# A change to a kernel

A Trainium2 kernel in Tile. Each change is traced through the code before it is run; then its result is given, and at the end why.

## The inputs

From the reference program:

~~~python
D_MODEL = 2048
BATCH = 1
SEQ = 256
DEPTH = 2
HEAD_DIM = 128
BR_WIDTH = 1024
N_BRANCH = 3
ROPE_THETA = 500000.0
ROPE_DIM = HEAD_DIM // 4
Q_BLOCK = 128
EPS = 1e-6
NEG_INF = -1e30
FORCE_SCORE = 1e6
DIFF_HEADS = BR_WIDTH // (2 * HEAD_DIM)
DIFF_NORM_EPS = 1e-5
NSA_HEADS = BR_WIDTH // HEAD_DIM
NSA_GROUPS = 2
NSA_REP = NSA_HEADS // NSA_GROUPS
CMP_LEN = 32
CMP_STRIDE = 16
SLC_LEN = 64
SLC_TOPK = 16
WINDOW = 512
SLC_Q_CHUNK = 64
SB_HEADS = BR_WIDTH // HEAD_DIM
NSA_KV = NSA_GROUPS * HEAD_DIM
IN_SPLITS = (
    2 * DIFF_HEADS * HEAD_DIM, 2 * DIFF_HEADS * HEAD_DIM, BR_WIDTH, BR_WIDTH,
    BR_WIDTH, NSA_KV, NSA_KV, NSA_KV, NSA_KV, NSA_KV, NSA_KV, 3 * NSA_HEADS, BR_WIDTH,
    BR_WIDTH, BR_WIDTH, BR_WIDTH, BR_WIDTH,
    N_BRANCH * D_MODEL,
)
N_IN = sum(IN_SPLITS)
kernel_name = "hybrid_diff_nsa_stickbreak_block"
_drawn_inputs = setup_inputs
def setup_inputs(seed: int = 0) -> dict:
    key = jax.random.key(seed)
    ks = jax.random.split(key, 20)
    f32 = jnp.float32
    def nrm(k, shape, s):
        return jax.random.normal(k, shape, f32) * s
    D = D_MODEL
    return {
        "x": nrm(ks[0], (BATCH, SEQ, D), 1.0),
        "c": nrm(ks[1], (BATCH, D), 1.0),
        "norm_pre_g": 1.0 + nrm(ks[2], (DEPTH, D), 0.05),
        "norm_post_g": 1.0 + nrm(ks[3], (DEPTH, D), 0.05),
        "w_ada": nrm(ks[4], (DEPTH, D, 3 * D), 0.5 * D ** -0.5),
        "b_ada": nrm(ks[5], (DEPTH, 3 * D), 0.01),
        "w_in": nrm(ks[6], (DEPTH, D, N_IN), D ** -0.5),
        "lambda_q1": nrm(ks[7], (DEPTH, HEAD_DIM), 0.1),
        "lambda_k1": nrm(ks[8], (DEPTH, HEAD_DIM), 0.1),
        "lambda_q2": nrm(ks[9], (DEPTH, HEAD_DIM), 0.1),
        "lambda_k2": nrm(ks[10], (DEPTH, HEAD_DIM), 0.1),
        "diff_norm_g": 1.0 + nrm(ks[11], (DEPTH, 2 * HEAD_DIM), 0.05),
        "cmp_pe_k": nrm(ks[12], (DEPTH, CMP_LEN, HEAD_DIM), 0.02),
        "cmp_w1_k": nrm(ks[13], (DEPTH, CMP_LEN * HEAD_DIM, HEAD_DIM), (CMP_LEN * HEAD_DIM) ** -0.5),
        "cmp_w2_k": nrm(ks[14], (DEPTH, HEAD_DIM, HEAD_DIM), HEAD_DIM ** -0.5),
        "cmp_pe_v": nrm(ks[15], (DEPTH, CMP_LEN, HEAD_DIM), 0.02),
        "cmp_w1_v": nrm(ks[16], (DEPTH, CMP_LEN * HEAD_DIM, HEAD_DIM), (CMP_LEN * HEAD_DIM) ** -0.5),
        "cmp_w2_v": nrm(ks[17], (DEPTH, HEAD_DIM, HEAD_DIM), HEAD_DIM ** -0.5),
        "w_branch": nrm(ks[18], (DEPTH, N_BRANCH, BR_WIDTH, D), BR_WIDTH ** -0.5),
        "w_out": nrm(ks[19], (DEPTH, D, D), D ** -0.5),
    }
def setup_inputs(seed=0):
    import zlib
    import numpy as np
    out = dict(_drawn_inputs(seed))
    spreads = {}
    factors = {'norm_post_g': 2.705,
     'b_ada': 3.169,
     'lambda_k1': 8.0,
     'lambda_q2': 3.947,
     'diff_norm_g': 3.988,
     'cmp_pe_k': 64.0,
     'cmp_pe_v': 32.617,
     'cmp_w1_k': 2.947,
     'cmp_w2_k': 2.901}
    for name, (base, spread) in spreads.items():
        noise = np.random.default_rng([zlib.crc32(name.encode()), seed]).standard_normal(out[name].shape)
        drawn = base * np.exp(spread * noise) if base else spread * noise
        out[name] = __import__('jax').numpy.asarray(drawn.astype(out[name].dtype))
    for name, factor in factors.items():
        out[name] = (out[name] * factor).astype(out[name].dtype)
    return out
~~~

## The kernel

This version passes the check below. Parts that the changes do not touch are left out, as marked.

~~~python
import math
from contextlib import ExitStack
import numpy as np
import concourse.bacc as bacc
import concourse.bass as bass
import concourse.tile as tile
from concourse import mybir
from concourse.masks import make_identity
F32 = mybir.dt.float32
F32R = mybir.dt.float32r
AF = mybir.ActivationFunctionType
OP = mybir.AluOpType
AX = mybir.AxisListType
P = 128
D = 2048
KD = D // P
S = 256
NT = S // P
DEPTH = 2
HD = 128
BW = 1024
KB = BW // P
# ... lines 23 to 30 left out
NW = 512
C_AQ, C_AK, C_AV, C_AZ = 0, 1024, 2048, 3072
C_NQ, C_NKV, C_NG, C_NZ = 4096, 5120, 6656, 6680
C_SQ, C_SK, C_SV, C_SZ = 7704, 8728, 9752, 10776
C_MG = 11800
# ... lines 36 to 66 left out
def body(ctx, tc, a, out):
# ... lines 68 to 70 left out
    wp = ep(tc.tile_pool(name="wp", bufs=1))
    big = ep(tc.tile_pool(name="big", bufs=1))
# ... lines 73 to 75 left out
    ps_mm = ep(tc.tile_pool(name="ps_mm", bufs=4, space=bass.MemoryType.PSUM))
    ps_at = ep(tc.tile_pool(name="ps_at", bufs=4, space=bass.MemoryType.PSUM))
    ep(tc.manual_schedule())
    def pbank():
        return ps_at.tile([P, NW], F32, tag="at", name="pbank")
    def mbank():
        return ps_mm.tile([P, NW], F32, tag="mm", name="mbank")
    def raw_tile():
        return wp.tile([P, 2 * NW], F32, tag="raw", name="raw", bufs=RAW_BUFS)
    def pj():
        return att.tile([P, NT, NW], F32, tag="pj", name="pj", bufs=5)
    def qk_tile():
        return att.tile([P, 4, S], F32, tag="qkT", name="qkT", bufs=3)
    def wk(n):
        return att.tile([P, NW], F32, tag="w", name="wk", bufs=WK_BUFS)[:, 0:n]
# ... lines 91 to 94 left out
    xs = big.tile([P, NT, D], F32, tag="mg", name="xs", bufs=1)
# ... lines 96 to 131 left out
    def vectors(l):
        n0, n1 = 64, 96
        pb = pbank()
# ... lines 135 to 140 left out
        if l == 0:
# ... lines 142 to 144 left out
            nc.vector.tensor_scalar(cT, th, 0.5, None, op0=OP.mult)
    def madd(acc, w, k, first):
        if first:
            nc.vector.tensor_scalar(acc, w, cT[:, k:k + 1], None, op0=OP.mult)
        else:
            nc.vector.scalar_tensor_tensor(acc, w, cT[:, k:k + 1], acc, op0=OP.mult, op1=OP.add)
    def colsum(pb, i, accs):
        for n, acc in enumerate(accs):
            nc.tensor.matmul(pb[:, i:i + 1], acc, ones[:, 0:1], start=(n == 0), stop=(n == len(accs) - 1))
    def finish_cols(l, third, dst, src, k0, n):
        vc = vcol[l]
        o = (V_BS, V_BC)[third] + k0
        nc.vector.tensor_add(dst[:, k0:k0 + n], src, vc[:, o:o + n])
        if third == 1:
            nc.vector.tensor_mul(dst[:, k0:k0 + n], dst[:, k0:k0 + n], vc[:, V_PG + k0:V_PG + k0 + n])
    def mod_cols(l):
        return [sm.tile([P, KD], F32, tag=f"col{l}{i}", name="col", bufs=1) for i in range(2)]
    def rms_rstd(ss, n, width, eps):
        ms = sm.tile([P, 8], F32, tag="ms", name="ms")
        nc.vector.tensor_scalar(ms[:, 0:n], ss, 1.0 / width, eps, op0=OP.mult, op1=OP.add)
# ... lines 165 to 167 left out
    def split(src, n, eng=None):
        wh = wp.tile([P, 2, NW], F32R, tag="wh", name="wh", bufs=4)
        wl = wp.tile([P, 2, NW], F32R, tag="wl", name="wl", bufs=4)
        nc.scalar.copy(wh[:, :, 0:n], src)
        (eng or nc.vector).tensor_tensor(wl[:, :, 0:n], src, wh[:, :, 0:n].bitcast(F32), op=OP.subtract)
        return wh, wl
    def mm3(o, hi, lo, wh, wl, first, last):
        nc.tensor.matmul(o, hi, wh, start=first, stop=False)
        nc.tensor.matmul(o, hi, wl, start=False, stop=False)
        nc.tensor.matmul(o, lo, wh, start=False, stop=last)
    class Sched:
        def __init__(self):
            self.tick_n = 0
            self.urgent = []
            self.lane = []
            self.last = {}
            self.bg = []
            self.bg_rate = 0.0
            self.bg_acc = 0.0
            self.width = 3
            self.gap = 2
        def add(self, g):
            self.lane.append(g)
            return g
# ... lines 192 to 199 left out
        def tick(self):
            self.tick_n += 1
            if self.urgent:
                self.urgent.pop(0)()
# ... lines 204 to 210 left out
        def step_bg(self):
            try:
                next(self.bg[0])
            except StopIteration:
                self.bg.pop(0)
                if self.bg:
                    self.step_bg()
        def flush_urgent(self):
            while self.urgent:
                self.urgent.pop(0)()
        def finish(self, gs):
            while any(g in self.lane for g in gs):
                for g in self.lane[:self.width]:
                    self.tick_n += 1
                    self.step(g)
        def flush_bg(self):
            while self.bg:
# ... lines 228 to 238 stand in the diff
            if i < n:
                j, h = halves[i]
                r = raw_tile().rearrange("p (k n) -> p k n", k=2)
                nc.sync.dma_start(r[:, :, 0:j.w], j.w_rows[:, 2 * h:2 * h + 2, j.c0:j.c0 + j.w])
                raws[i] = r
        def cast(i):
            if i < n:
                j, h = halves[i]
                casts[i] = split(raws.pop(i)[:, :, 0:j.w], j.w)
                load(i + RAW_AHEAD)
        for i in range(RAW_AHEAD):
            load(i)
        cast(0)
        pre()
        for i in range(1, L_CAST):
            cast(i)
# ... lines 255 to 261 stand in the diff
            sc.tick()
            wh, wl = casts.pop(i)
            w = j.w
            for t in range(NT):
# ... lines 266 to 272 stand in the diff
        c0 = third * D + j * NW
        wv = a["w_ada"][l].rearrange("(k p) n -> p k n", p=P)
        nu = KD // 2
        acc = big.tile([P, NW], F32, tag="acc", name="acc", bufs=1)
        def load(u):
            w = raw_tile().rearrange("p (k n) -> p k n", k=2)
            nc.sync.dma_start(w, wv[:, 2 * u:2 * u + 2, c0:c0 + NW])
            return w
        nxt = load(0)
        yield
        for u in range(nu):
            w = nxt
            if u + 1 < nu:
                nxt = load(u + 1)
            for k in range(2):
                madd(acc, w[:, k], 2 * u + k, u == 0 and k == 0)
            yield
        done(acc)
        yield
    def bg_cols(l):
        cols = mod_cols(l)
        def done(acc, third, j):
            pb = pbank()
            for i in range(4):
                colsum(pb, i, [acc[:, i * P:(i + 1) * P]])
            finish_cols(l, third, cols[third], pb[:, 0:4], 4 * j, 4)
        for third in range(2):
# ... lines 300 to 308 stand in the diff
            pgb = wk(NW)
            nc.sync.dma_start(pgb, a["norm_post_g"][l:l + 1, sl].to_broadcast((P, NW)))
            pb = pbank()
            nc.tensor.matmul(pb, ones, acc, start=True, stop=True)
            nc.vector.tensor_add(gp[:, sl], pb, gb)
# ... lines 314 to 320 stand in the diff
        return rms_rstd(ss, 1, D, EPS)
    def norm_x(xs, t, ssx):
        H = D // 2
        for j in range(2):
            sq = raw_tile()
            nc.scalar.activation(sq, xs[:, t, j * H:(j + 1) * H], AF.Square, accum_out=ssx[:, 2 * t + j:2 * t + j + 1])
        rstd = x_rstd(ssx, t)
        for j in range(2):
            nc.vector.tensor_scalar(xs[:, t, j * H:(j + 1) * H], xs[:, t, j * H:(j + 1) * H], rstd[:, 0:1], None,
                                    op0=OP.mult)
    def h_chunks(xn, k2, hh, hl, shift, scale):
        pb = pbank()
        for j in range(2):
            for t in range(NT):
                nc.tensor.transpose(pb[:, (2 * j + t) * P:(2 * j + t + 1) * P],
                                    xn[:, t, (2 * k2 + j) * P:(2 * k2 + j + 1) * P], ident)
        hf = wk(NW)
        for j in range(2):
            k = 2 * k2 + j
            sl = slice(j * S, (j + 1) * S)
            if j == 0:
                nc.vector.tensor_scalar(hf[:, sl], pb[:, sl], scale[:, k:k + 1], shift[:, k:k + 1],
                                        op0=OP.mult, op1=OP.add)
            else:
                nc.scalar.activation(hf[:, sl], pb[:, sl], AF.Identity, scale=scale[:, k:k + 1],
                                     bias=shift[:, k:k + 1])
        dh = hh[:, 2 * k2:2 * k2 + 2].rearrange("p k s -> p (k s)")
        dl = hl[:, 2 * k2:2 * k2 + 2].rearrange("p k s -> p (k s)")
        nc.scalar.copy(dh, hf)
        nc.vector.tensor_sub(dl, hf, dh.bitcast(F32))
    def evac(ps, dst, c0=0, w=NW):
        def f():
            for t in range(NT):
                nc.scalar.copy(dst[:, t, 0:w], ps[t][:, c0:c0 + w])
        return f
    def gate_evac(ps, dst, off, w, src_off=0):
        ths = []
        def f():
            for t in range(NT):
                th = wk(NW)
                nc.scalar.activation(th[:, 0:w], ps[t][:, src_off:src_off + w], AF.Tanh, scale=0.5)
                ths.append(th)
        def g():
            for t in range(NT):
                src = ps[t][:, src_off:src_off + w]
                nc.vector.scalar_tensor_tensor(dst[:, t, off:off + w], ths[t][:, 0:w], 1.0, src,
                                               op0=OP.add, op1=OP.mult)
        return [f, g]
    def rope(x, nh):
        for t in range(NT):
            v = x[:, t].rearrange("p (h d) -> p h d", d=HD)[:, 0:nh, 0:ROPE_DIM]
            sw = v.rearrange("p h (two f) -> p h two f", two=2)[:, :, ::-1, :]
            c = cosT[:, t].unsqueeze(1).to_broadcast((P, nh, ROPE_DIM))
            s = sinT[:, t].rearrange("p (two f) -> p two f", two=2).unsqueeze(1).to_broadcast((P, nh, 2, 16))
            tmp = sm.tile([P, 4, ROPE_DIM], F32, tag="ropet", name="ropet", bufs=2)
            nc.vector.tensor_mul(tmp[:, 0:nh].rearrange("p h (two f) -> p h two f", two=2), sw, s)
            nc.vector.tensor_mul(v, v, c)
            nc.vector.tensor_add(v, v, tmp[:, 0:nh])
    def post_T(x, nh, key, st):
        if nh:
            rope(x, nh)
            yield
        dst = st[key] = qk_tile()
        for t in range(NT):
            pb = pbank()
            for j in range(4):
                nc.tensor.transpose(pb[:, j * P:(j + 1) * P], x[:, t, j * P:(j + 1) * P], ident)
            nc.scalar.copy(dst[:, :, t * P:(t + 1) * P], pb.rearrange("p (j q) -> p j q", j=4))
            if t == NT - 1:
                st["ok"].add(key)
            yield
# ... lines 392 to 394 left out
    def y_tiles():
        yh = big.tile([P, 4, S], F32R, tag="yh", name="yh", bufs=2)
        yl = big.tile([P, 4, S], F32R, tag="yl", name="yl", bufs=2)
        return yh, yl
    def y_split(dh, dl, src):
        nc.scalar.mul(dh, src, 0.5)
        nc.vector.scalar_tensor_tensor(dl, src, 0.5, dh.bitcast(F32), op0=OP.mult, op1=OP.subtract)
# ... lines 402 to 419 left out
        for c, (lo, hi) in enumerate(((0, 128), (128, 256), (256, 512), (512, 768))):
# ... lines 421 to 424 left out
        pb = pbank()
# ... lines 426 to 430 left out
    def diff_head(hh, st, hf, zg, neglam, yt):
# ... lines 432 to 478 left out
        pb = pbank()
# ... lines 480 to 485 left out
    def stick_head(r, st, hf, yt):
        yield from need(st, f"cq{hf}", f"ck{hf}")
        qT, kT, v, zs = (st[f"c{n}{hf}"] for n in "qkvz")
        pb = pbank()
        nc.tensor.matmul(pb[:, 0:128], qT[:, r, 0:128], kT[:, r, 0:128], start=True, stop=True)
        nc.tensor.matmul(pb[:, 128:384], qT[:, r, 128:256], kT[:, r, 0:256], start=True, stop=True)
        sg = wk(384)
        nc.scalar.activation(sg, pb[:, 0:384], AF.Tanh, scale=0.5 * SCALE)
        yield
        nc.vector.scalar_tensor_tensor(sg, sg, 1.0, halfm, op0=OP.add, op1=OP.mult)
        un = wk(384)
        nc.vector.tensor_scalar(un, sg, -1.0, 1.0, op0=OP.mult, op1=OP.add)
        ib = wk(386)
        nc.gpsimd.memset(ib[:, 128:129], 1.0)
        nc.gpsimd.memset(ib[:, 385:386], 1.0)
        for (u0, w, i0) in ((0, 128, 0), (128, 256, 129)):
            u = un[:, u0:u0 + w][:, ::-1]
            on = ones[:, 0:1].to_broadcast((P, w))
            nc.vector.tensor_tensor_scan(ib[:, i0:i0 + w][:, ::-1], u, on, 1.0, op0=OP.mult, op1=OP.mult)
        for (u0, w, i0) in ((0, 128, 0), (128, 256, 129)):
            nc.vector.tensor_mul(sg[:, u0:u0 + w], sg[:, u0:u0 + w], ib[:, i0 + 1:i0 + w + 1])
        yield
        aT = transpose_to(sg, 3)
        yield
        po = pbank()
        vr = v[:, :, r * P:(r + 1) * P]
        nc.tensor.matmul(po[:, 0:128], aT[:, 0:128], vr[:, 0], start=True, stop=True)
        nc.tensor.matmul(po[:, 128:256], aT[:, 128:256], vr[:, 0], start=True, stop=False)
        nc.tensor.matmul(po[:, 128:256], aT[:, 256:384], vr[:, 1], start=False, stop=True)
        y = wk(256)
        nc.vector.tensor_mul(y.rearrange("p (t d) -> p t d", t=2), po[:, 0:256].rearrange("p (t d) -> p t d", t=2),
                             zs[:, :, r * P:(r + 1) * P])
        yield
        pb = pbank()
        for t in range(NT):
            nc.tensor.transpose(pb[:, t * P:(t + 1) * P], y[:, t * P:(t + 1) * P], ident)
        y_split(yt[0][:, r], yt[1][:, r], pb[:, 0:S])
    def compress(l, srcT, pe0, w1, w2, out):
        w2t = att.tile([P, P], F32, tag="w2t", name="w2t", bufs=2)
        nc.sync.dma_start(w2t, a[w2][l])
        wv = a[w1][l].rearrange("(c p) n -> p c n", p=P)
# ... lines 527 to 567 left out
    def nsa_post_kv(kv, st, b):
        rope(kv, 2)
        yield
        if b == 0:
            st["kwsT"] = qk_tile().rearrange("p (g b) s -> p g b s", g=2)
        kwsT = st["kwsT"]
        for t in range(NT):
            pb = pbank()
            for g in range(2):
                nc.tensor.transpose(pb[:, g * P:(g + 1) * P], kv[:, t, g * P:(g + 1) * P], ident)
            nc.scalar.copy(kwsT[:, :, b, t * P:(t + 1) * P],
                           pb[:, 0:2 * P].rearrange("p (g q) -> p g q", g=2))
        st["ok"].add(f"kw{b}")
        yield
    def nsa_cmp(g, st, po):
# ... lines 583 to 611 left out
        nc.vector.tensor_tensor(ecf, ecf, mx.unsqueeze(2).to_broadcast((P, 8, N_CMP)), op=OP.subtract)
# ... lines 613 to 616 left out
        nc.vector.tensor_reduce(sums, ecf, axis=AX.X, op=OP.add)
# ... lines 618 to 622 left out
        nc.vector.tensor_tensor(ecf, ecf, rc.unsqueeze(2).to_broadcast((P, 8, N_CMP)), op=OP.mult)
        for t in range(NT):
            nc.vector.tensor_mul(pc_pad[:, t, :, 0:N_CMP], ec[:, t],
                                 c01[:, t, 0:N_CMP].unsqueeze(1).to_broadcast((P, 4, N_CMP)))
# ... lines 627 to 629 left out
        for t in range(NT):
            po.append(pbank())
# ... lines 632 to 634 left out
    def nsa_head(g, r, st, po):
# ... lines 636 to 651 left out
        for c, (lo, hi) in enumerate([(0, 128), (128, 256), (256, 512), (512, 768)]):
            nc.vector.tensor_scalar(e[:, lo:hi], e[:, lo:hi], gr[:, c:c + 1], None, op0=OP.mult)
# ... lines 654 to 659 left out
        rs = slice(r * P, (r + 1) * P)
# ... lines 661 to 668 left out
    def nsa_out(po, st, g, yt, heads):
        while any(h in sc.lane for h in heads) or f"bzr{g}" not in st:
# ... lines 671 to 673 left out
        for t in range(NT):
            y = wk(NW)
            nc.vector.tensor_mul(y, po[t], zs[:, t])
            ys.append(y)
        yield
        for t in range(NT):
            pb = pbank()
            for j in range(4):
                nc.tensor.transpose(pb[:, j * P:(j + 1) * P], ys[t][:, j * P:(j + 1) * P], ident)
            tsl = slice(t * P, (t + 1) * P)
            y_split(yt[0][:, :, tsl], yt[1][:, :, tsl], pb.rearrange("p (j q) -> p j q", j=4))
            yield
    def lam_scalar(l):
        lt = vcol[l][:, V_LQ:V_LQ + 4]
        lp = sm.tile([P, 2], F32, tag="lp", name="lp", bufs=2)
        nc.vector.tensor_mul(lp, lt[:, 0:2], lt[:, 2:4])
        pb = pbank()
        nc.tensor.matmul(pb[:, 0:2], ones, lp, start=True, stop=True)
        le = sm.tile([P, 2], F32, tag="le", name="le", bufs=2)
        nc.scalar.activation(le, pb[:, 0:2], AF.Exp)
        li = 0.8 - 0.6 * math.exp(-0.3 * l)
        nl = sm.tile([P, 1], F32, tag="neglam", name="neglam", bufs=2)
        nc.vector.tensor_sub(nl, le[:, 1:2], le[:, 0:1])
        nc.vector.tensor_scalar(nl, nl, -li, None, op0=OP.add)
        dg = sm.tile([P, 2 * HD], F32, tag="dg", name="dg", bufs=DEPTH)
# ... lines 699 to 767 stand in the diff
        started = {}
        def begin():
            st["hh"] = big.tile([P, KD, S], F32R, tag="hh", name="hh", bufs=1)
            st["hl"] = big.tile([P, KD, S], F32R, tag="hl", name="hl", bufs=1)
            if l > 0:
                for k2 in range(KD // 2):
# ... lines 774 to 780 stand in the diff
        def h_act(k, t):
            tsl = slice(t * P, (t + 1) * P)
# ... lines 783 to 789 stand in the diff
                before = begin
            jobs.append(Job(w_in, c0, KD, w, h_act, before, done))
        jobs_begun = []
# ... lines 793 to 817 stand in the diff
        def merged_T(j):
            if j == 0:
                st["mh"] = big.tile([P, KD, S], F32R, tag="hh", name="mh", bufs=1)
                st["ml"] = big.tile([P, KD, S], F32R, tag="hl", name="ml", bufs=1)
            for k2 in (2 * j, 2 * j + 1):
                yield
                pb = pbank()
                for i in range(2):
                    for t in range(NT):
                        nc.tensor.transpose(pb[:, (2 * i + t) * P:(2 * i + t + 1) * P],
                                            st["merged"][:, t, (2 * k2 + i) * P:(2 * k2 + i + 1) * P], ident)
                dh = st["mh"][:, 2 * k2:2 * k2 + 2].rearrange("p k s -> p (k s)")
                dl = st["ml"][:, 2 * k2:2 * k2 + 2].rearrange("p k s -> p (k s)")
                y_split(dh, dl, pb)
        def branch_merge(br, yts, tasks):
# ... lines 833 to 839 stand in the diff
                        nc.scalar.activation(sg[:, t], ps[t], AF.Tanh, scale=0.5)
                sc.urgent.append(f)
            def y_done(ps, j):
                def f():
# ... lines 844 to 853 stand in the diff
                sc.urgent.append(f)
# ... lines 855 to 904 stand in the diff
            def chain():
                yield from need(st, "kcT")
                dst = st["kcT"]
                yield from compress(l, dst[:, 0:2], V_LQ + 32, "cmp_w1_k", "cmp_w2_k", st["bk"])
                yield from nsa_kcmp(st["bk"], kcmpT)
# ... lines 910 to 916 stand in the diff
            x = pj()
            v = att.tile([P, NT, 2 * P], F32, tag="vkv", name="vkv", bufs=2)
            st["vsw"].append(v)
            ek, ev = evac(ps, x, 0, 2 * P), evac(ps, v, 2 * P, 2 * P)
# ... lines 921 to 928 stand in the diff
        def launch_b(g):
            yt = y_tiles()
            st[f"yb{g}"] = yt
            po = []
            cm = sc.add(nsa_cmp(g, st, po))
            heads = [sc.add(nsa_head(g, r, st, po)) for r in range(4)]
            fin = sc.add(nsa_out(po, st, g, yt, [cm] + heads))
            st[f"tb{g}"] = [cm] + heads + [fin]
        w1 = (NGATE + NW) // 2
        def gz1(ps):
            gs = sm.tile([P, NT, NGATE], F32, tag="gs", name="gs", bufs=1)
            st["gs"] = gs
            st["bz0"] = pj()
            def f():
                for t in range(NT):
                    nc.scalar.activation(gs[:, t], ps[t][:, 0:NGATE], AF.Tanh, scale=0.5)
                nc.vector.tensor_scalar(gs, gs, 0.5, 0.5, op0=OP.mult, op1=OP.add)
            sc.urgent.append(f)
            sc.urgent.extend(gate_evac(ps, st["bz0"], 0, w1 - NGATE, NGATE))
        def gz2(ps):
            sc.urgent.extend(gate_evac(ps, st["bz0"], w1 - NGATE, w1))
            sc.urgent.append(lambda: (st.update(bzr0=1), launch_b(0)))
        proj_T(C_NQ, "bq0", 4)
        hjob(C_NG, gz1, w1)
# ... lines 953 to 959 stand in the diff
                    sc.flush_urgent()
                sc.finish([st["tm"][k // 4]])
            tsl = slice(t * P, (t + 1) * P)
            return st["mh"][:, k, tsl], st["ml"][:, k, tsl]
        def wout_before():
            sc.flush_bg()
            st["ssq"] = sm.tile([P, NT, D // NW], F32, tag="ssq", name="ssq", bufs=1)
            st["xo"] = []
            for t in range(NT):
                for j in range(2):
                    x = pj().rearrange("p t n -> p (t n)")
                    nc.sync.dma_start(x, x_dram[l][t][:, j * 1024:(j + 1) * 1024])
                    st["xo"].append(x)
        def o_done(ps, j):
            def f():
                if j == 0:
                    st["oo"] = big.tile([P, NT, D], F32, tag="mg", name="oo", bufs=1)
                sl = slice(j * NW, (j + 1) * NW)
                for t in range(NT):
                    nc.scalar.activation(st["oo"][:, t, sl], ps[t], AF.Square, accum_out=st["ssq"][:, t, j:j + 1])
                    nc.vector.tensor_mul(st["oo"][:, t, sl], ps[t], st["gp"][:, sl])
            sc.urgent.append(f)
        wo = a["w_out"][l].rearrange("(k p) n -> p k n", p=P)
        for j in range(D // NW):
            jobs.append(Job(wo, j * NW, KD, NW, m_act, wout_before if j == 0 else None,
                            lambda ps, j=j: o_done(ps, j)))
        def end():
            sc.flush_urgent()
            oo = st["oo"]
            rs = []
            for t in range(NT):
                ss = sm.tile([P, 1], F32, tag="sso", name="sso")
                nc.vector.tensor_reduce(ss, st["ssq"][:, t], axis=AX.X, op=OP.add)
                rstd = rms_rstd(ss, 1, D, EPS)
                rs.append(rstd)
            H = D // 2
            ssx = sm.tile([P, 2 * NT], F32, tag="ssx", name="ssx", bufs=1)
            for t in range(NT):
                for j in range(2):
                    sl = slice(j * H, (j + 1) * H)
                    nc.vector.scalar_tensor_tensor(oo[:, t, sl], oo[:, t, sl], rs[t][:, 0:1], st["xo"][2 * t + j],
                                                   op0=OP.mult, op1=OP.add)
                    nc.sync.dma_start(x_dram[l + 1][t][:, sl], oo[:, t, sl])
                    if l + 1 < DEPTH:
                        sq = raw_tile()
                        nc.scalar.activation(sq, oo[:, t, sl], AF.Square, accum_out=ssx[:, 2 * t + j:2 * t + j + 1])
            if l + 1 < DEPTH:
                for t in range(NT):
                    rstd = x_rstd(ssx, t)
                    for j in range(2):
                        v = oo[:, t, j * H:(j + 1) * H]
                        if t == 0:
                            nc.vector.tensor_scalar(v, v, rstd[:, 0:1], None, op0=OP.mult)
                        else:
                            nc.scalar.mul(v, v, rstd[:, 0:1])
            S_["xs"] = oo
            if l + 1 < DEPTH:
                S_["mcols"] = S_["ncols"]
        return pre, begin_rest, end
    S_ = {"mcols": mod_cols(0)}
    jobs = []
    pre0, rest0, end0 = layer(0, S_, jobs)
    ends = [end0]
    for l in range(1, DEPTH):
        n0 = len(jobs)
        _, _, e = layer(l, S_, jobs)
        b, prev_end = jobs[n0].before, ends[-1]
        jobs[n0].before = lambda b=b, prev_end=prev_end: (prev_end(), b())
        ends.append(e)
    def pre():
        pre0()
        nc.sync.dma_start(con, a["consts"])
        S_["lam"] = {}
        sc.lane.insert(0, misc())
# ... lines 1034 to 1057 left out
~~~

## The check

Each version is built for the chip and then run in the instruction-level simulator with its race detector on. The run must end, and the outputs must be finite and agree with the reference within bounds. A version can fail by a data race, a semaphore race, a deadlock, NaN or inf, wrong values, a read of memory that it has not written, or a refusal by the build. The simulator fills memory that was never written with NaN and refuses most reads of bytes that still belong to an earlier tile. Tile gives a tile its slot at its first write; tiles of one tag take their slots in the order in which the code first writes them, while other ready work may be reordered; a deadlock over slots is found when the kernel is built.

## Change 1, to the kernel above

~~~diff
--- before.py
+++ after.py
@@ -228,11 +228,11 @@
                 self.step_bg()
     sc = Sched()
     class Job:
-        def __init__(self, w_rows, c0, nk, w, act, before=None, done=None):
+        def __init__(self, w_rows, c0, nk, w, act, before=None, done=None, k0=0):
             self.w_rows, self.c0, self.nk, self.w, self.act = w_rows, c0, nk, w, act
-            self.before, self.done = before, done
+            self.before, self.done, self.k0 = before, done, k0
     def run_jobs(jobs, pre):
-        halves = [(j, h) for j in jobs for h in range(j.nk // 2)]
+        halves = [(j, h) for j in jobs for h in range(j.k0 // 2, j.nk // 2)]
         n = len(halves)
         raws, casts = {}, {}
         def load(i):
@@ -255,7 +255,7 @@
         for i in range(n):
             j, h = halves[i]
             cast(i + L_CAST)
-            if h == 0:
+            if 2 * h == j.k0:
                 if j.before is not None:
                     j.before()
                 j.ps = [mbank() for _ in range(NT)]
@@ -266,7 +266,7 @@
                 for kk in range(2):
                     k = 2 * h + kk
                     hi, lo = j.act(k, t)
-                    mm3(j.ps[t][:, 0:w], hi, lo, wh[:, kk, 0:w], wl[:, kk, 0:w], k == 0, k == j.nk - 1)
+                    mm3(j.ps[t][:, 0:w], hi, lo, wh[:, kk, 0:w], wl[:, kk, 0:w], k == j.k0, k == j.nk - 1)
             if h == j.nk // 2 - 1:
                 j.done(j.ps)
     def ada_steps(l, third, j, done):
@@ -300,9 +300,11 @@
             for j in range(D // NW):
                 sc.bg.append(ada_steps(l, third, j, lambda acc, third=third, j=j: done(acc, third, j)))
         return cols
-    def bg_gate(l):
-        gp = big.tile([P, D], F32, tag="gp", name="gp", bufs=1)
+    def bg_gate(l, st):
         def done(acc, j):
+            if j == 0:
+                st["gp"] = big.tile([P, D], F32, tag="gp", name="gp", bufs=1)
+            gp = st["gp"]
             sl = slice(j * NW, (j + 1) * NW)
             gb = wk(NW)
             nc.sync.dma_start(gb, a["b_ada"][l:l + 1, 2 * D + j * NW:2 * D + (j + 1) * NW].to_broadcast((P, NW)))
@@ -314,7 +316,6 @@
             nc.vector.tensor_mul(gp[:, sl], gp[:, sl], pgb)
         for j in range(D // NW):
             sc.bg.append(ada_steps(l, 2, j, lambda acc, j=j: done(acc, j)))
-        return gp
     def x_rstd(ssx, t):
         ss = sm.tile([P, 1], F32, tag="ssn", name="ssn")
         nc.vector.tensor_add(ss, ssx[:, 2 * t:2 * t + 1], ssx[:, 2 * t + 1:2 * t + 2])
@@ -699,69 +700,95 @@
         nc.sync.dma_start(dg, a["diff_norm_g"][l:l + 1, :].to_broadcast((P, 2 * HD)))
         nc.vector.tensor_scalar(dg, dg, 1.0 - li, None, op0=OP.mult)
         return nl, dg
-    def start_layer0(hh, hl, w_in, cols, mcols):
-        ps = [[mbank() for _ in range(NT)] for _ in range(2)]
-        ps.append([pbank() for _ in range(NT)])
+    def start_layer0(hh, hl, w_in, cols, parts, plan, mcols):
         wv = a["w_ada"][0].rearrange("(k p) n -> p k n", p=P)
         CW = 2 * P
         NP = KD // 2
-        seq = [(k2, u) for k2 in range(NP) for u in range(NP + len(cols))]
-        raws = {}
+        seq = []
+        done_k = [0] * len(cols)
+        for p in range(NP):
+            ws = [(i, k) for i, ks in plan[p] for k in ks]
+            assert all(k < p for _, k in ws)
+            for u in range(NP):
+                seq.append(("a", p, u))
+                lo, hi = u * len(ws) // NP, (u + 1) * len(ws) // NP
+                seq.extend(("w",) + x for x in ws[lo:hi])
+        ends = {(i, ks[-1]) for pl in plan for i, ks in pl}
+        begins = {(i, ks[0]) for pl in plan for i, ks in pl}
+        raws, banks, accs = {}, {}, {}
+        events = {}
         state = [0]
-        def ada_load(dst, k2, u):
-            v = dst.rearrange("p (k h n) -> p k h n", k=2, h=2)
-            for h in range(2):
-                c0 = h * D + k2 * CW
-                nc.sync.dma_start(v[:, :, h], wv[:, 2 * u:2 * u + 2, c0:c0 + CW])
-            return dst.rearrange("p (k n) -> p k n", k=2)
         def load_next():
-            if state[0] < len(seq):
-                k2, u = seq[state[0]]
-                if u < NP:
-                    raws[k2, u] = ada_load(raw_tile(), k2, u)
+            n = state[0]
+            if n < len(seq):
+                kind, x, y = seq[n]
+                r = raw_tile()
+                if kind == "a":
+                    v = r.rearrange("p (k h n) -> p k h n", k=2, h=2)
+                    for h in range(2):
+                        c0 = h * D + x * CW
+                        nc.sync.dma_start(v[:, :, h], wv[:, 2 * y:2 * y + 2, c0:c0 + CW])
                 else:
-                    r = raw_tile().rearrange("p (k n) -> p k n", k=2)
-                    c0 = cols[u - NP]
-                    nc.sync.dma_start(r, w_in[:, 2 * k2:2 * k2 + 2, c0:c0 + NW])
-                    raws[k2, u] = r
+                    c0 = cols[x]
+                    nc.sync.dma_start(r.rearrange("p (k n) -> p k n", k=2),
+                                      w_in[:, 2 * y:2 * y + 2, c0:c0 + NW])
+                raws[n] = r.rearrange("p (k n) -> p k n", k=2)
                 state[0] += 1
-        def take(k2, u):
-            return raws.pop((k2, u))
-        def matmuls(k2, wts):
-            for i, (wh, wl) in enumerate(wts):
+        def at(s, f):
+            events.setdefault(s, []).append(f)
+        def colsums(p):
+            pb = pbank()
+            for i in range(4):
+                colsum(pb, i, [acc[:, i * P:(i + 1) * P] for acc in accs[p]])
+            for third in range(2):
+                finish_cols(0, third, mcols[third], pb[:, 2 * third:2 * third + 2], 2 * p, 2)
+            h_chunks(xs, p, hh, hl, mcols[0], mcols[1])
+        def matmuls(i, k2, wh, wl):
+            if (i, k2) in begins:
+                banks[i] = [mbank() for _ in range(NT)]
+            for t in range(NT):
+                tsl = slice(t * P, (t + 1) * P)
                 for kk in range(2):
                     k = 2 * k2 + kk
-                    for t in range(NT):
-                        tsl = slice(t * P, (t + 1) * P)
-                        mm3(ps[i][t], hh[:, k, tsl], hl[:, k, tsl], wh[:, kk], wl[:, kk], k == 0, k == KD - 1)
+                    mm3(banks[i][t], hh[:, k, tsl], hl[:, k, tsl], wh[:, kk], wl[:, kk],
+                        (i, k2) in begins and kk == 0, (i, k2) in ends and kk == 1)
+        def spill(i):
+            first = done_k[i] == 0
+            done_k[i] = 1
+            for t in range(NT):
+                if first:
+                    nc.scalar.copy(parts[i][:, t], banks[i][t])
+                else:
+                    nc.vector.tensor_add(parts[i][:, t], parts[i][:, t], banks[i][t])
         for _ in range(RAW_BUFS - 1):
             load_next()
         vectors(0)
         ssx = sm.tile([P, 2 * NT], F32, tag="ssx", name="ssx", bufs=1)
         for t in range(NT):
             norm_x(xs, t, ssx)
-        prev = None
-        for k2 in range(NP):
-            accs = [wk(NW), wk(NW)]
-            for u in range(NP):
-                w = take(k2, u)
+        def run_events(n):
+            for f in events.pop(n, ()):
+                f()
+        for n, (kind, x, y) in enumerate(seq):
+            w = raws.pop(n)
+            if kind == "a":
+                if y == 0:
+                    accs[x] = [wk(NW), wk(NW)]
                 for k in range(2):
-                    madd(accs[k], w[:, k], 2 * u + k, u == 0)
-                load_next()
-            if prev is not None:
-                matmuls(*prev)
-            wts = []
-            for i in range(len(cols)):
-                wts.append(split(take(k2, NP + i), NW, nc.gpsimd))
-                load_next()
-            pb = pbank()
-            for i in range(4):
-                colsum(pb, i, [acc[:, i * P:(i + 1) * P] for acc in accs])
-            for third in range(2):
-                finish_cols(0, third, mcols[third], pb[:, 2 * third:2 * third + 2], 2 * k2, 2)
-            h_chunks(xs, k2, hh, hl, mcols[0], mcols[1])
-            prev = (k2, wts)
-        return ps, lambda: matmuls(*prev)
+                    madd(accs[x][k], w[:, k], 2 * y + k, y == 0)
+                if y == NP - 1:
+                    at(n + 1, lambda p=x: colsums(p))
+            else:
+                wh, wl = split(w, NW, nc.gpsimd)
+                at(n + 3, lambda i=x, k=y, wh=wh, wl=wl: matmuls(i, k, wh, wl))
+                if (x, y) in ends:
+                    at(n + 4, lambda i=x: spill(i))
+            load_next()
+            run_events(n)
+        def rest():
+            for n in sorted(events):
+                run_events(n)
+        return rest
     def layer(l, S_, jobs):
         w_in = a["w_in"][l].rearrange("(k p) n -> p k n", p=P)
         st = {"tm": [], "ok": set()}
@@ -774,7 +801,7 @@
                     h_chunks(S_["xs"], k2, st["hh"], st["hl"], *S_["mcols"])
                 begin_rest()
         def begin_rest():
-            st["gp"] = bg_gate(l)
+            bg_gate(l, st)
             if l + 1 < DEPTH:
                 S_["ncols"] = bg_cols(l + 1)
             sc.bg_rate = 0.42 if l + 1 < DEPTH else 0.16
@@ -783,7 +810,14 @@
             return st["hh"][:, k, tsl], st["hl"][:, k, tsl]
         def hjob(c0, done, w=NW, before=None):
             if c0 in started:
-                done(started[c0])
+                pt, k0 = started[c0]
+                def tail(ps):
+                    def f():
+                        for t in range(NT):
+                            nc.vector.tensor_add(pt[:, t], pt[:, t], ps[t])
+                    sc.urgent.append(f)
+                    done([pt[:, t] for t in range(NT)], pt)
+                jobs.append(Job(w_in, c0, KD, w, h_act, before, tail, k0))
                 return
             if l > 0 and not jobs_begun:
                 jobs_begun.append(1)
@@ -793,25 +827,40 @@
         pre = None
         if l == 0:
             begin()
-            first = (C_AQ, C_AK, C_AV)
-            banks, pre = start_layer0(st["hh"], st["hl"], w_in, first, S_["mcols"])
-            started.update(zip(first, banks))
+            first = [C_MG + j * NW for j in range(4)] + [C_AQ, C_AK, C_AV, C_AZ]
+            gpv = big.tile([P, D], F32, tag="gp", name="gpv", bufs=1).rearrange("p (j t n) -> p j t n", j=2, t=NT)
+            qv = qk_tile().rearrange("p j s -> p (j s)").rearrange("p (t n) -> p t n", t=NT)
+            parts = [gpv[:, 0], gpv[:, 1], qv] + [pj() for _ in range(5)]
+            lo, hi = range(4), range(4, 8)
+            plan = [[]] + [[(i, ks) for i in ts] for ts, ks in (
+                (lo, [0]), (hi, [0, 1]), (lo, [1, 2]), (hi, [2, 3]), (lo, [3, 4]), (hi, [4, 5]), (lo, [5, 6]))]
+            pre = start_layer0(st["hh"], st["hl"], w_in, first, parts, plan, S_["mcols"])
+            for i, c0 in enumerate(first):
+                started[c0] = parts[i], (14 if i < 4 else 12)
         def proj_T(c0, key, nh, post=None):
-            def done(ps):
-                x = pj()
-                sc.urgent.append(evac(ps, x))
-                sc.add(post_T(x, nh, key, st))
-                if post is not None:
-                    post()
+            def done(ps, x=None):
+                e = None
+                if x is None:
+                    x = pj()
+                    e = evac(ps, x)
+                def f():
+                    if e is not None:
+                        e()
+                    sc.add(post_T(x, nh, key, st))
+                    if post is not None:
+                        post()
+                sc.urgent.append(f)
             hjob(c0, done)
         def proj_v(c0, key):
-            def done(ps):
-                st[key] = pj()
-                sc.urgent.append(evac(ps, st[key]))
+            def done(ps, x=None):
+                if x is None:
+                    x = pj()
+                    sc.urgent.append(evac(ps, x))
+                st[key] = x
             hjob(c0, done)
         def proj_z(c0, key, post):
-            def done(ps):
-                st[key] = pj()
+            def done(ps, x=None):
+                st[key] = pj() if x is None else x
                 sc.urgent.extend(gate_evac(ps, st[key], 0, NW))
                 sc.urgent.append(post)
             hjob(c0, done)
@@ -833,7 +882,12 @@
             wb = a["w_branch"][l, br].rearrange("(k p) n -> p k n", p=P)
             sigs = {}
             def m_done(ps, j):
-                sg = pj()
+                if br == 0:
+                    if "merged" not in st:
+                        st["merged"] = big.tile([P, NT, D], F32, tag="mg", name="merged", bufs=1)
+                    sg = st["merged"][:, :, j * NW:(j + 1) * NW]
+                else:
+                    sg = pj()
                 sigs[j] = sg
                 def f():
                     for t in range(NT):
@@ -844,10 +898,8 @@
                     sg = sigs[j]
                     for t in range(NT):
                         dst = st["merged"][:, t, j * NW:(j + 1) * NW]
-                        if br == 0:
-                            nc.vector.scalar_tensor_tensor(dst, sg[:, t], 1.0, ps[t], op0=OP.add, op1=OP.mult)
-                        else:
-                            nc.vector.scalar_tensor_tensor(sg[:, t], sg[:, t], 1.0, ps[t], op0=OP.add, op1=OP.mult)
+                        nc.vector.scalar_tensor_tensor(sg[:, t], sg[:, t], 1.0, ps[t], op0=OP.add, op1=OP.mult)
+                        if br != 0:
                             nc.gpsimd.tensor_tensor(dst, dst, sg[:, t], op=OP.add)
                     if br == 1:
                         st["tm"].append(sc.add(merged_T(j)))
@@ -855,50 +907,57 @@
             def y_before():
                 sc.flush_urgent()
                 sc.finish([g for key in tasks for g in st[key]])
-                if "merged" not in st:
-                    st["merged"] = big.tile([P, NT, D], F32, tag="mg", name="merged", bufs=1)
             def y_act(k, t):
                 yh, yl = st[yts[k // 4]]
                 tsl = slice(t * P, (t + 1) * P)
                 return yh[:, k % 4, tsl], yl[:, k % 4, tsl]
-            for j in range(D // NW):
-                hjob(C_MG + br * D + j * NW, lambda ps, j=j: m_done(ps, j))
-            for j in range(D // NW):
-                jobs.append(Job(wb, j * NW, KB, NW, y_act, y_before if j == 0 else None,
-                                lambda ps, j=j: y_done(ps, j)))
-        for hf in range(2):
+            def m_jobs():
+                for j in range(D // NW):
+                    hjob(C_MG + br * D + j * NW, lambda ps, x=None, j=j: m_done(ps, j))
+            def y_jobs():
+                for j in range(D // NW):
+                    jobs.append(Job(wb, j * NW, KB, NW, y_act, y_before if j == 0 else None,
+                                    lambda ps, j=j: y_done(ps, j)))
+            return m_jobs, y_jobs
+        def launch_a(hf):
+            z = st[f"az{hf}"]
+            for t in range(NT):
+                zv = z[:, t].rearrange("p (h d) -> p h d", h=2)
+                nc.gpsimd.tensor_tensor(zv, zv, S_["lam"][l][1].unsqueeze(1).to_broadcast((P, 2, 2 * HD)),
+                                        op=OP.mult)
+            yt = y_tiles()
+            st[f"ya{hf}"] = yt
+            st[f"ta{hf}"] = [sc.add(diff_head(i, st, hf, z, S_["lam"][l][0], yt)) for i in range(2)]
+        def launch_c(hf):
+            yt = y_tiles()
+            st[f"yc{hf}"] = yt
+            st[f"tc{hf}"] = [sc.add(stick_head(i, st, hf, yt)) for i in range(4)]
+        def proj_a(hf):
             o = hf * NW
-            def launch_a(hf=hf):
-                z = st[f"az{hf}"]
-                for t in range(NT):
-                    zv = z[:, t].rearrange("p (h d) -> p h d", h=2)
-                    nc.gpsimd.tensor_tensor(zv, zv, S_["lam"][l][1].unsqueeze(1).to_broadcast((P, 2, 2 * HD)),
-                                            op=OP.mult)
-                yt = y_tiles()
-                st[f"ya{hf}"] = yt
-                st[f"ta{hf}"] = [sc.add(diff_head(i, st, hf, z, S_["lam"][l][0], yt))
-                                 for i in range(2)]
             proj_T(C_AQ + o, f"aq{hf}", 4)
             proj_T(C_AK + o, f"ak{hf}", 4)
             proj_v(C_AV + o, f"av{hf}")
-            proj_z(C_AZ + o, f"az{hf}", launch_a)
-        branch_merge(0, ["ya0", "ya1"], ["ta0", "ta1"])
-        for hf in range(2):
-            o = hf * NW
-            def launch_c(hf=hf):
-                yt = y_tiles()
-                st[f"yc{hf}"] = yt
-                st[f"tc{hf}"] = [sc.add(stick_head(i, st, hf, yt))
-                                 for i in range(4)]
-            proj_T(C_SQ + o, f"cq{hf}", 0)
-            proj_T(C_SK + o, f"ck{hf}", 0)
-            proj_v(C_SV + o, f"cv{hf}")
-            proj_z(C_SZ + o, f"cz{hf}", launch_c)
-        branch_merge(2, ["yc0", "yc1"], ["tc0", "tc1"])
+            proj_z(C_AZ + o, f"az{hf}", lambda: launch_a(hf))
+        mA, yA = branch_merge(0, ["ya0", "ya1"], ["ta0", "ta1"])
+        mC, yC = branch_merge(2, ["yc0", "yc1"], ["tc0", "tc1"])
+        mB, yB = branch_merge(1, ["yb0", "yb1"], ["tb0", "tb1"])
+        proj_a(0)
+        mA()
+        proj_a(1)
+        proj_v(C_SV, "cv0")
+        proj_z(C_SZ, "cz0", lambda: None)
+        yA()
+        proj_T(C_SQ, "cq0", 0)
+        proj_T(C_SK, "ck0", 0, lambda: launch_c(0))
+        proj_T(C_SQ + NW, "cq1", 0)
+        proj_T(C_SK + NW, "ck1", 0)
+        proj_v(C_SV + NW, "cv1")
+        proj_z(C_SZ + NW, "cz1", lambda: launch_c(1))
+        mC()
+        yC()
         def kc_done(ps):
             x = pj()
-            sc.urgent.append(evac(ps, x))
-            sc.add(post_T(x, 2, "kcT", st))
+            e = evac(ps, x)
             st["bk"], st["bv"] = [], []
             kcmpT = att.tile([P, 2 * N_CMP], F32, tag="kcmpT", name="kcmpT", bufs=1)
             st["kcmpT"] = kcmpT
@@ -910,7 +969,11 @@
                 st["ok"].add("kcmp")
                 yield from compress(l, dst[:, 2:4], V_LQ + 64, "cmp_w1_v", "cmp_w2_v", st["bv"])
                 st["ok"].add("vcmp")
-            sc.add(chain())
+            def f():
+                e()
+                sc.add(post_T(x, 2, "kcT", st))
+                sc.add(chain())
+            sc.urgent.append(f)
         def kv_done(ps, b):
             if b == 0:
                 st["vsw"] = []
@@ -921,8 +984,8 @@
             def f():
                 ek()
                 ev()
+                sc.add(nsa_post_kv(x, st, b))
             sc.urgent.append(f)
-            sc.add(nsa_post_kv(x, st, b))
         hjob(C_NKV, kc_done)
         for b in range(2):
             hjob(C_NKV + (b + 1) * NW, lambda ps, b=b: kv_done(ps, b))
@@ -953,7 +1016,8 @@
         hjob(C_NG + w1, gz2, w1)
         proj_T(C_NQ + NW, "bq1", 4, lambda: launch_b(1))
         proj_z(C_NZ + NW, "bz1", lambda: st.update(bzr1=1))
-        branch_merge(1, ["yb0", "yb1"], ["tb0", "tb1"])
+        mB()
+        yB()
         def m_act(k, t):
             if t == 0 and k % 4 == 0:
                 if len(st["tm"]) <= k // 4:
~~~

### Trace

1. Hunks in order.
- `Job` gains `k0`. `halves`, the `before` test and the `start` flag now begin at `k0`.
- `bg_gate(l, st)` creates tag "gp" (one slot) only in `done` for j == 0.
- `start_layer0` is rewritten: one `seq` of "a" and "w" loads, `events`, `spill` into `parts`, and mm banks per group.
- `hjob` turns a started column block into a short tail job. Its `tail` queues an urgent `tensor_add(pt, pt, ps)`.
- `parts` takes "gp", one "qkT" and five "pj" slots; `k0` is 14 for the four MG blocks and 12 for AQ, AK, AV, AZ.
- `proj_T/v/z` accept a ready tile `x`. `m_done` for br 0 writes its tanh into `merged` (tag "mg").
- The job order changes, and `sc.add` calls move into urgent functions.

2. Layer-0 plan, counted by hand. `plan[1]` gives lo [0], `plan[2]` hi [0,1], and so on to `plan[7]` lo [5,6]. The lo blocks cover k2 = 0..6, so k = 0..13, and `k0` = 14 fits. The hi blocks cover k2 = 0..5, so k = 0..11, and `k0` = 12 fits. The assertion `k < p` holds: at p=7 the largest k is 6, and at p=6 it is 5. No contraction row is lost or doubled.

3. Does `spill` run after its matmuls? The matmuls are set at n+3 and the spill at n+4 of the same "w" entry, and the trailing `rest` runs sorted keys. The first spill copies and later ones add, so every part is written before it is read. The start flag comes from `begins` with kk == 0, one per output tile. ScalarE and VectorE may read PSUM, and the destinations are SBUF, so the operands are legal.

4. Tag "gp": can the new `st["gp"]` be written before the last read of `gpv`? `ada_steps` yields once, then eight times, so `done` comes at the tenth background step. At rate 0.42 that is about 24 ticks. The last readers of `gpv` are the urgent functions of MG0 and MG1, which step 6 places by tick 15. This closes on the counted ticks, subject to the unprinted part of `tick`.

5. "mg": `merged` is first written by the first MG tanh. `xs` is last read by the final `h_chunks`, issued in `rest`, before the jobs. "pj": the five parts hold all five slots; the next `pj()` is for AQ of half 1, written after those jobs. Whether each earlier tile is released in time rests partly on unprinted `diff_head` lines.

6. Tail jobs and the urgent queue. AQ is halves 0,1; AK 2,3; AV 4,5; AZ 6,7; MG0..MG3 are 8, 9, 10, 11; the second AQ block starts at half 12 with 16 jobless-of-`k0` rows, that is 8 halves. Each half calls `sc.tick()` once, and its printed line is `if self.urgent: self.urgent.pop(0)()`, one pop.
- After half 1: add AQ, post AQ, popped at 2 and 3. After half 3: add AK, post AK, popped at 4 and 5. After half 5: add AV, popped at 6.
- After half 7: add AZ, tanh, gate multiply, `launch_a`, popped at 8, 9, 10, 11.
- Halves 8 to 11 each append two more: add Mi and tanh Mi.
- So add M0 pops at 12, tanh M0 at 13, add M1 at 14, tanh M1 at 15, add M2 at 16.

7. Correction to step 6: KD is 16, so `j.nk // 2` is 8 halves for the second AQ block, halves 12 to 19. The phrase about rows there has no other effect.

8. The mm banks: `ps_mm` has bufs=4 and each job takes NT = 2, so a job reuses the pair of the job two earlier. MG2 (half 10) takes MG0's pair, still to be read by add M0, issued at tick 12. MG3 (half 11) takes MG1's, read at tick 14. The second AQ block (half 12) takes MG2's, read at tick 16. Each matmul is therefore written in the code before the read that frees its bank. Is this only a stall? It is if VectorE can reach those adds without needing TensorE.

9. What stands ahead of add M2 on VectorE? Every iteration runs `cast(i + L_CAST)` before the tick. `split` does `nc.scalar.copy(wh...)`, then a VectorE subtract reading `wh`. Tags "wh" and "wl" have bufs=4, one tile per half. The cast at i = 16 makes half 16+L_CAST and needs the slot of half 12+L_CAST, which is released by that half's matmuls. These follow half 12's matmuls on TensorE, and the Trainium skill states that matmuls start and complete in program order.

10. Closing the cycle for half 12: its matmul waits for MG2's banks, so for add M2. Add M2 is issued in tick 16, after the VectorE subtract of cast 16+L_CAST. That subtract waits for the ScalarE copy into `wh`, and the copy waits for the matmul of half 12+L_CAST, behind half 12. The Trainium skill describes VectorE's and ScalarE's queues as strict FIFO. The same holds earlier: add M1 at tick 14 follows cast 14+L_CAST, which needs half 10+L_CAST, at or past half 11 for L_CAST of 1 or more. The value of L_CAST is left out, but any value of 1 or more closes a ring.

11. Can something break it? `manual_schedule` is entered, so the written order is the order considered. `flush_urgent` would drain the queue, but it is printed only in `y_before`, `m_act` and `end`, all later than half 16. The remaining lines of `tick` are not printed; the printed line removes one entry. In the older code these blocks were not tail jobs: their `done` ran with finished banks, and real jobs had at least four halves, so the queue did not lag behind two jobs.

12. Remaining places. `post_T` is now added after the tail addition, so `rope` reads complete sums. `launch_c` follows the projections, and `need` covers the keys. `launch_a` reads `S_["lam"]` at tick 11; the lines of `misc` that fill it are left out.

13. Weighing: arithmetic coverage, operands and the "gp" reuse look sound. The one-half MG jobs queue two urgents each while one is popped per half, so PSUM frees lag behind the weight casts that precede them on VectorE. The forecast is a slot cycle among TensorE, ScalarE and VectorE around halves 11 to 16, found at build. The doubt lies in the unprinted part of `tick` and in how far ready work may be reordered.

Verdict before the run: it deadlocks (chance of passing: 30 in 100).

### Result

The version deadlocked.

~~~text
DeadlockException: Deadlock detected!
Tile mbank_2031 (needed by I-2043, InstMatmult from kernel.py::175) is waiting for a slot of tag 'mm' of pool 'ps_mm' (bufs=4); all of that tag's slots are held by mbank_1980, mbank_1981, mbank_2003, mbank_2004.
Tile wh_2055 (needed by I-2057, InstTensorCopy from kernel.py::171) is waiting for a slot of tag 'wh' (without tag= or offset=, a tile's tag is its name) of pool 'wp' (bufs=4); all of that tag's slots are held by wh_1946, wh_1974, wh_1997, wh_2025.
Tile raw_2087 (needed by I-2088, InstDMACopy from kernel.py::242) is waiting for a slot of tag 'raw' (without tag= or offset=, a tile's tag is its name) of pool 'wp' (bufs=7); all of that tag's slots are held by raw_1950, raw_1978, raw_2001, raw_2009, raw_2029, raw_2059, raw_2067.
If the tiles on a line above must be live at the same time, raise bufs= for their tag or give some of them another tag.
  line 1118, in kernel: with tile.TileContext(nc) as tc, ExitStack() as ctx:
~~~

## Trying a fix

Step 10 found this ring. In the message mbank_2031 is MG2's bank, half 10; mbank_1980 and mbank_1981 are MG0's, held for add M0 at tick 12. wh_2055, cast at iteration 11, needs half 10's wh_1946, which likely makes L_CAST 3.

~~~diff
--- before.py
+++ after.py
@@ -813,8 +813,6 @@
                 pt, k0 = started[c0]
                 def tail(ps):
-                    def f():
-                        for t in range(NT):
-                            nc.vector.tensor_add(pt[:, t], pt[:, t], ps[t])
-                    sc.urgent.append(f)
+                    for t in range(NT):
+                        nc.vector.tensor_add(pt[:, t], pt[:, t], ps[t])
                     done([pt[:, t] for t in range(NT)], pt)
                 jobs.append(Job(w_in, c0, KD, w, h_act, before, tail, k0))
~~~

Each tail now reads its two banks at the end of its own job, before the next cast, so a bank's last read precedes its reuse two jobs later. The queued functions still follow the sum. Fewer pops move launch_a from tick 11 to tick 10, as in the kernel before the change, and MG tanh to ticks 11 to 14. The five pj and three qkT slots, timed by left-out lane lines, could hide a second deadlock. Chance of passing: 77 in 100.

The patched version passed the check.

The run confirms the order: the sum moved out of the queue, the build ends and the check passes, though not on a chip. The patch cures the fault and gives up the deferral: VectorE meets each sum before the next cast's subtract. "Step 10 found this ring" is loose: step 10 closed rings for halves 12 and 11; this one is at half 10. Calling `sc.flush_urgent()` before a job takes its banks might also serve, untested.

## Why change 1 failed

The deciding rule comes from the code and the message: a slot's last reader must not stand behind work that waits for that slot, directly or through another slot. Before the change, `done(started[c0])` created no tail jobs for AQ, AK and AV, while AZ and the MG blocks were full jobs of eight halves. One pop per half was then enough to issue a bank's reads before its reuse two jobs later.

On a chip. The build stops while the instructions are being ordered, so no program exists and nothing reaches a chip.

The trace in hindsight. The forecast of a deadlock was right. Steps 6 and 8 decided it: one pop per half, add M0 at tick 12, four `mm` banks. Step 13 is false in "around halves 11 to 16": the first blocked job is MG2 at half 10. Step 8 had its bank wait, but step 10 closed rings only for halves 12 and 11. For half 10, the cast at iteration 11 makes half 14, with `L_CAST` taken as 3, and needs half 10's `wh` slot; add M0, issued at tick 12, stands behind that cast's subtract on VectorE.

Step 6's "16 jobless-of-`k0` rows" was put right by step 7. Step 5 is false in "issued in `rest`": `plan[7]` gives eight "w" entries, one after each "a" entry, so the last `colsums`, with its `h_chunks`, runs at the final entry of the loop in `start_layer0`, which is still before the jobs. Step 11 is false in "their `done` ran with finished banks": in the older code `done(started[c0])` ran while `layer` listed the jobs, before `pre` issued the last matmuls, and only the queued reads came after them.

The result settles step 11's doubts: neither the unprinted part of `tick` nor reordering broke the ring. Step 4's background timing and step 5's `pj` releases rested partly on left-out lines; the patched version, which passed with the MG tanh and `launch_a` a little earlier, supports both.

To carry over. When a change shortens jobs that share a small PSUM tag, count the ticks from each job's matmuls to the queued read that frees its banks, and check which work that waits for a slot, here the casts, stands ahead of that read on its engine.
